# A change to a kernel

A Trainium2 kernel in raw Bass. Each change is traced through the code before it is run; then its result is given, and at the end why.

## The inputs

From the reference program:

~~~python
D_MODEL = 1024
BATCH = 1
SEQ = 1024
DEPTH = 1
DEC_BATCH = 8
DEC_SEQ = 4
PAST_LEN = 2048
PAGE_SIZE = 128
M_HEADS = 4
M_HEAD_DIM = D_MODEL // 8
D_A = M_HEADS * M_HEAD_DIM
CONV_W = 4
M_CHUNK = 128
N_HEADS = 8
HEAD_DIM = D_MODEL // 16
D_B = N_HEADS * HEAD_DIM
KV_GROUPS = 2
HEADS_PER_GROUP = N_HEADS // KV_GROUPS
KV_W = KV_GROUPS * HEAD_DIM
CMP_STRIDE = 16
CMP_BLOCK = 2 * CMP_STRIDE
SLC_BLOCK = 64
N_SELECT = 16
WINDOW = 512
Q_BLOCK = 128
D_FF = -(-8 * D_MODEL // (3 * 256)) * 256
RMS_EPS = 1e-6
NEG = -1e30
BIG = 1e30
SIZES = (2 * D_A, D_A, D_A, M_HEADS, M_HEADS, D_B, KV_W, KV_W, KV_W, KV_W, KV_W, KV_W, 3 * N_HEADS, 2 * D_MODEL)
SPLITS = tuple(int(s) for s in np.cumsum(SIZES)[:-1])
D_IN = sum(SIZES)
kernel_name = "hybrid_mlstm_nsa_decoder_step"
~~~

The reference program's inputs, by name, type and shape:

~~~text
x_prompt: float32 [1, 1024, 1024]
x_sample: float32 [8, 4, 1024]
cache_k_cmp: float32 [1, 160, 128, 2, 64]
cache_v_cmp: float32 [1, 160, 128, 2, 64]
cache_k_slc: float32 [1, 160, 128, 2, 64]
cache_v_slc: float32 [1, 160, 128, 2, 64]
state_k_win: float32 [1, 8, 512, 2, 64]
state_v_win: float32 [1, 8, 512, 2, 64]
state_conv: float32 [1, 8, 3, 1024]
state_C: float32 [1, 8, 4, 128, 128]
state_n: float32 [1, 8, 4, 128]
state_m: float32 [1, 8, 4]
page_table: int32 [8, 16]
norm_mix: float32 [1, 1024]
w_in: float32 [1, 1024, 5408]
b_in: float32 [1, 5408]
conv_w: float32 [1, 4, 1024]
conv_b: float32 [1, 1024]
cmp_pos_k: float32 [1, 32, 64]
cmp_pos_v: float32 [1, 32, 64]
cmp_proj_k: float32 [1, 64, 64]
cmp_proj_v: float32 [1, 64, 64]
m_norm: float32 [1, 512]
w_a: float32 [1, 512, 1024]
w_b: float32 [1, 512, 1024]
w_o: float32 [1, 1024, 1024]
norm_ffn: float32 [1, 1024]
w_ffn_in: float32 [1, 1024, 5632]
w_ffn_out: float32 [1, 2816, 1024]
norm_final: float32 [1024]
~~~

## The kernel

This version passes the check below. Parts that the changes do not touch are left out, as marked.

~~~python
import math
from contextlib import ExitStack
import numpy as np
import concourse.bass as bass
from concourse import mybir
F32 = mybir.dt.float32
I32 = mybir.dt.int32
F32R = mybir.dt.float32r
U32 = mybir.dt.uint32
ALU = mybir.AluOpType
ACT = mybir.ActivationFunctionType
AX = mybir.AxisListType
P = 128
DM = 1024
KD = DM // P
SEQ = 1024
NB, NT = 8, 4
NS_TOK = NB * NT
TOK = SEQ + NS_TOK
QT = SEQ // P
TT = QT + 1
PAST, PAGE = 2048, 128
MH, MD = 4, 128
DA = MH * MD
CW = 4
NH, HD, NG = 8, 64, 2
HG = NH // NG
GD = NG * HD
# ... lines 29 to 31 left out
NBLK = PAST // SBLK + 1
WIN = 512
DFF = 2816
FT = DFF // P
# ... lines 36 to 45 left out
CH = TOK // 3
NCH = TOK // CH
# ... lines 48 to 51 left out
    def __init__(self, eng, sem, start=0):
        self.eng, self.sem, self.n = eng, sem, start
# ... lines 54 to 59 left out
        for bank, cols in pieces:
# ... lines 61 to 65 left out
        for bank, cols in pieces:
# ... lines 67 to 82 left out
class Compress:
# ... lines 84 to 93 left out
        off = spare
# ... lines 95 to 114 left out
        for kv, src in enumerate((k.cmp_proj_k, k.cmp_proj_v)):
# ... lines 116 to 121 left out
    def gather(self, pool, u):
        k = self.k
        if u >= 2:
            pool.wait_ge(self.s_prod, 2 * (u - 1))
        cache = (k.cache_k_cmp, k.cache_v_cmp)[u % 2]
        pool.indirect_dma_start(
            out=self.x[u % 2][:], out_offset=None,
            in_=cache[0].rearrange("q (s j) g d -> (q s) (j g d)", j=STRIDE),
            in_offset=bass.IndirectOffsetOnAxis(ap=k.page_idx[:, u // 2:u // 2 + 1], axis=0))\
            .then_inc(self.s_x[u % 2], 16)
# ... lines 132 to 140 left out
        for kv, src in enumerate((k.o_k_cmp, k.o_v_cmp)):
# ... lines 142 to 205 left out
class ChunkGates:
# ... lines 207 to 248 left out
    def take_samples(self, dve, small):
        dve.tensor_copy(self.s_u[:], small[0:MH, SEQ:TOK])
        dve.tensor_copy(self.s_lf[:], small[32:32 + MH, SEQ:TOK]).then_inc(self.s_token, 1)
# ... lines 252 to 256 left out
        link = self.link = Chain(dve, self.s_chain)
# ... lines 258 to 273 left out
        link, k = self.link, self.k
# ... lines 275 to 290 left out
        link = self.link
# ... lines 292 to 305 left out
    def arguments(self, dve):
        link, k = self.link, self.k
# ... lines 308 to 317 left out
        dve.tensor_tensor(self.drop[:], self.start[:], last, ALU.subtract).then_inc(self.s_args, 1)
# ... lines 319 to 368 left out
        src = self.spread[0:NS_TOK, :].rearrange("p (q x) -> p q x", q=4)[:, :, 0:MH]
# ... lines 370 to 388 left out
def stage_project(k):
    nc, ps = k.nc, k.ps
    KB, NRAW, NSPLIT, LEAD = 4, 2, 3, 2
    PER = KD // KB
# ... lines 393 to 407 left out
    off = k.RING_OFF
# ... lines 409 to 415 left out
    tmp = [k.at(f"feat_tmp{i}", k.AQ_OFF + i * TOK * 4, [P, TOK]) for i in range(2)]
# ... lines 417 to 420 left out
    off = k.AT_OFF + 2 * TOK * 4
# ... lines 422 to 456 left out
        kind, i = feats[j]
# ... lines 458 to 475 left out
        kind, i = feats[j]
        if kind in ("ks", "kw"):
# ... lines 478 to 481 left out
    with nc.Block() as block:
        @block.sync
        def _(sp):
# ... lines 485 to 517 left out
            for n in range(NRAW, NBK):
                load(n)
                j, late = n // PER - 4, n % PER == 0
# ... lines 521 to 549 left out
        def _(pool):
# ... lines 551 to 569 left out
            for n in range(NBK):
                if n + LEAD < NBK:
                    split(n + LEAD)
                for u in range(2, NU):
                    if step_block[2 * (u - 2)] + 1 == n:
                        if u < NU - 1:
                            cmp.gather(pool, u)
# ... lines 577 to 579 left out
        def _(act):
# ... lines 581 to 642 left out
            def evac(j):
# ... lines 644 to 661 left out
                elif kind == "q":
# ... lines 663 to 665 left out
                    ins = act.activation(chunks(k.aq[:, i, :]), src, ACT.Identity, bias=k.cols[:, b:b + 1],
# ... lines 667 to 727 left out
        def _(dve):
# ... lines 729 to 757 left out
            for g in range(NG):
                for i in range(HG):
                    ins = dve.memset(k.q_scale[g * HD:(g + 1) * HD, i:i + 1], QSCALE / SLOPES[g * HG + i])
# ... lines 761 to 780 left out
            for kd in range(KD):
# ... lines 782 to 784 left out
                dve.scalar_tensor_tensor(hT_l[:, kd, :], src, g, hT_h[:, kd, :].bitcast(F32), ALU.mult, ALU.subtract)\
                   .then_inc(s_xl, 1)
            def convolve(i):
# ... lines 788 to 791 left out
                link(dve.tensor_scalar(out[:, 0:SEQ], buf[:, 0:SEQ], tap[CW - 1], b, ALU.mult, ALU.add))
                for t in range(1, CW):
                    link(dve.scalar_tensor_tensor(out[:, t:SEQ], buf[:, 0:SEQ - t], tap[CW - 1 - t],
                                                  out[:, t:SEQ], ALU.mult, ALU.add))
# ... lines 796 to 800 left out
                link(dve.tensor_copy(ext[:, :, CW - 1:], buf[:, SEQ:TOK].rearrange("p (b t) -> p b t", b=NB)))
                cs = out[:, SEQ:TOK].rearrange("p (b t) -> p b t", b=NB)
# ... lines 803 to 837 left out
        def _(pe):
# ... lines 839 to 873 left out
            def turn_tail(i):
# ... lines 875 to 880 left out
                pe.transpose(ps[0:CO, 6, 0:P], pre[i % 2][:, SEQ - CW + 1:TOK], k.ident[:])
# ... lines 882 to 917 left out
                if n == G0 + 20:
                    gates.spread_decay(pe)
# ... lines 920 to 925 stand in the diff
        t = k.at(name, off, shape)
        size = 4
# ... lines 928 to 933 left out
    assert off <= k.HT_OFF
    C_s = k.at("C_samples", k.RING_OFF, [P, NB * MH, V1])
    off = k.WORK_OFF
# ... lines 937 to 939 left out
    kept = [k.at("num_kept0", k.PACK_OFF, [P, QT // 2, MH, V1]), work("num_kept1", [P, QT // 2, MH, V1])]
    assert QT // 2 * MH * V1 * 4 <= k.WORK_OFF - k.PACK_OFF
# ... lines 942 to 944 left out
    den, r, tmp, shift = (work(f"ln_{name}", [P, TT, MH]) for name in ("den", "r", "tmp", "shift"))
    n_cols, n_rows = work("n_cols", [P, NB * MH + MH]), k.n_rows
# ... lines 947 to 952 stand in the diff
    near = k.HT_OFF + 2 * NG * SEQ * 4 + NG * HD * 4
    k.dist = k.at("distances", near, [P, SEQ + k.LW + k.LC])
    near += (SEQ + k.LW + k.LC) * 4
    k.has_cmp = k.at("has_block", near, [P, 1])
# ... lines 957 to 963 stand in the diff
        if n < 2 * NG:
            return k.kT[own, w, 0:SEQ], k.keys_hl[g][w][own, :], k.keys_hl[g][w][other, :]
        g = n - 2 * NG
        own, other = slice(g * HD, (g + 1) * HD), slice((1 - g) * HD, (2 - g) * HD)
        return k.kc_p[own, 0:HD], k.cmp_hl[g][own, :], k.cmp_hl[g][other, :]
# ... lines 969 to 972 left out
    s_num, s_dc, s_c, s_var, s_root = (k.sem("num_product"), k.sem("dC_product"), k.sem("C_updated"),
                                       k.sem("var_ready"), k.sem("root_ready"))
    s_hn, s_hnt, s_at, s_out, s_chain = (k.sem("hn_ready"), k.sem("hn_turned"), k.sem("aT_ready"),
                                         k.states_stored, k.sem("mlstm_chain"))
# ... lines 977 to 982 stand in the diff
        return (P if c < S else NS_TOK), slice(c * P, min((c + 1) * P, TOK))
    def heads(bank, n):
# ... lines 985 to 990 left out
    with nc.Block() as block:
# ... lines 992 to 1001 left out
        def _(pool):
# ... lines 1003 to 1010 left out
            pool.memset(k.kc_p[:, HD - 1:HD], 0.0).then_inc(s_pad, 1)
            io = dict(allow_small_or_imprecise_dtypes=True)
            def distances(c):
                if c == 0:
                    pool.iota(dist, pattern=[[1, SEQ]], base=-(SEQ - P), channel_multiplier=-1, **io)\
                        .then_inc(s_tab, 1)
                elif c == 1:
                    pool.wait_ge(s_tab, 1)
                    pool.affine_select(out=dist, in_=dist, compare_op=ALU.is_ge, fill=NEG, base=SEQ - P,
                                       pattern=[[-1, SEQ]], channel_multiplier=1)
# ... lines 1021 to 1026 left out
                elif c == 3:
                    pool.iota(dist_w, pattern=[[1, k.LW]], base=-(k.LW - P), channel_multiplier=-1, **io)\
                        .then_inc(s_tab, 1)
                elif c == 4:
                    pool.wait_ge(s_tab, 3)
                    pool.affine_select(out=dist_w, in_=dist_w, compare_op=ALU.is_ge, fill=NEG, base=WIN,
                                       pattern=[[-1, k.LW]], channel_multiplier=1).then_inc(s_tab, 1)
                elif c == 5:
                    pool.wait_ge(s_tab, 4)
                    pool.affine_select(out=dist_w, in_=dist_w, compare_op=ALU.is_ge, fill=NEG, base=0,
                                       pattern=[[1, k.LW]], channel_multiplier=-1)
# ... lines 1038 to 1042 left out
            for c in range(S):
                pool.wait_ge(s_exp, MH * (c + 1))
                if c == 4:
                    pool.wait_ge(s_num, 3)
# ... lines 1047 to 1055 left out
            pool.wait_ge(s_mask, S + 1)
            for h in range(MH):
                eh = weight[0:NS_TOK, h, 0:NS_TOK].rearrange("p (b t) -> p b t", b=NB)
# ... lines 1059 to 1064 stand in the diff
            pe.transpose(ps[:, DC, 0:NB * MH], n_in[:], k.ident[0:NB * MH, 0:NB * MH]).then_inc(s_nt, 1)
            def ahead(c):
                n, t = tokens(c)
# ... lines 1068 to 1084 left out
                for h in range(MH):
                    mm = pe.matmul(heads(ST, n)[0:n, h], k.qk[:, MH + h, t], k.qk[:, h, t], start=True, stop=True)
# ... lines 1087 to 1092 left out
            def turn_out(c, bank):
                n, _ = tokens(c)
                pe.wait_ge(s_hn, c + 1)
                for h in range(MH):
                    mm = pe.transpose(heads(bank, n)[:, h], num_of(c)[0:n, h, 0:MD], k.ident[0:n, 0:n])
                mm.then_inc(s_hnt, 1)
            ahead(0)
            for c in range(S + 1):
# ... lines 1101 to 1105 left out
                if c >= BACK:
                    turn_out(c - BACK, DC + 1)
# ... lines 1108 to 1116 left out
                for h in range(MH):
                    pe.matmul(pair(NUM, h)[0:n], wt[c % 2][0:n, h, 0:n], k.v_aug[0:n, c, h, :], start=True, stop=False)
                    if c < S:
                        mm = pe.matmul(pair(NUM, h), qi[c % 2][:, h, :], C_p[:, h, :], start=False, stop=True)
                    else:
                        for b in range(NB):
                            mm = pe.matmul(pair(NUM, h)[0:n], q_b[:, h, b * NS_TOK:(b + 1) * NS_TOK],
                                           C_s[:, b * MH + h, :], start=False, stop=(b == NB - 1))
                mm.then_inc(s_num, 1)
                if c >= BACK:
                    pe.wait_ge(s_at, c - BACK + 1)
                if c < S:
                    pe.wait_ge(s_kws, c + 1)
                    if c == 0:
                        pe.wait_ge(s_nt, 2)
                    for h in range(MH):
                        mm = pe.matmul(pair(DC, h), kws[c % 2][:, h, :], k.v_aug[:, c, h, :], start=True, stop=True)
# ... lines 1134 to 1144 stand in the diff
                        for h in range(MH):
# ... lines 1146 to 1151 stand in the diff
            pe.transpose(ps[0:NB * MH + MH, KT, 0:P], n_cols[:], k.ident[:]).then_inc(s_nt, 1)
        @block.scalar
        def _(act):
# ... lines 1155 to 1170 left out
            def keep(c):
                act.wait_ge(s_num, c + 1)
                for h in range(0, MH, 2):
                    ins = act.copy(num_of(c)[:, h:h + 2, :].rearrange("p h v -> p (h v)"), ps[:, NUM + h // 2, 0:2 * V1])
                ins.then_inc(s_kept, 1)
            def root(lot):
                c0, c1, n = lots[lot]
                act.wait_ge(s_var, lot + 1)
                act.activation(tmp[0:n, c0:c1, :], tmp[0:n, c0:c1, :], ACT.Sqrt).then_inc(s_root, 1)
            def normed(c):
                n, t = tokens(c)
                act.wait_ge(s_r, 1 if c < S // 2 else 2 if c < S else 3)
                for h in range(MH):
                    src = num_of(c)[:, h, 0:MD] if c < S else pair(NUM, h)[0:n, 0:MD]
                    ins = act.activation(num_of(c)[0:n, h, 0:MD], src, ACT.Identity, bias=shift[0:n, c, h:h + 1],
                                         scale=r[0:n, c, h:h + 1])
                ins.then_inc(s_hn, 1)
# ... lines 1188 to 1190 left out
            for c in range(S):
# ... lines 1192 to 1196 left out
                if c < 3 * NG:
# ... lines 1198 to 1200 left out
                    act.copy(h, src).then_inc(s_keys_h, 1)
# ... lines 1202 to 1228 left out
        def _(dve):
# ... lines 1230 to 1244 left out
            def weights(c):
# ... lines 1246 to 1248 left out
                dve.tensor_tensor(wt[c % 2][0:n, :, 0:n], heads(ST, n)[0:n], weight[0:n, :, 0:n], ALU.mult)\
                   .then_inc(s_wt, 1)
            def sample_states():
# ... lines 1252 to 1259 left out
                for b in range(NB):
                    dve.wait_ge(s_dc, S + b + 1)
                    for h in range(MH):
                        i = b * MH + h
# ... lines 1264 to 1270 stand in the diff
                    dve.wait_ge(s_kept, c + 1)
                else:
                    dve.wait_ge(s_num, c + 1)
                for h in range(MH):
                    src = num_of(c)[:, h] if c < S else pair(NUM, h)[0:n]
# ... lines 1276 to 1284 left out
            def scale_and_shift(lot):
                c0, c1, n = lots[lot]
                d, q, v, m = den[0:n, c0:c1], r[0:n, c0:c1], tmp[0:n, c0:c1], mv[0:n, c0:c1]
# ... lines 1288 to 1302 left out
            def gated_output(c, bank):
                n, t = tokens(c)
                dve.wait_ge(s_hnt, c + 1)
                for h in range(MH):
                    ins = dve.scalar_tensor_tensor(k.aT[:, h, t], heads(bank, n)[:, h],
                                                   k.cols[:, k.c_m_norm + h:k.c_m_norm + h + 1], k.aT[:, h, t],
                                                   ALU.mult, ALU.mult)
                ins.then_inc(s_at, 1)
            scaled_queries(0)
            weights(0)
            for c in range(S + 1):
# ... lines 1314 to 1322 left out
                if c >= BACK:
                    gated_output(c - BACK, DC + 1)
                if 1 <= c <= 3 * NG:
                    src, h, l = key_parts(c - 1)
                    dve.wait_ge(s_keys_h, c)
                    dve.tensor_tensor(l, src, h.bitcast(F32), ALU.subtract)
# ... lines 1329 to 1334 left out
class SampleTables:
    def __init__(self, k):
        self.half, self.wa = NB // 2, WIN // P
        self.rows = NH * NT
        off = k.KT_OFF
# ... lines 1340 to 1349 left out
        self.before = k.at("block_before", off, [P, NBLK, NBLK])
        off += NBLK * NBLK * 4
        assert off <= k.CMP_OFF
        off = k.ROWS_OFF
# ... lines 1354 to 1360 left out
        self.ids = col("row_id", 1, I32)
        self.ints = [col(f"row_int{i}", 1, I32) for i in range(3)]
        self.slope, self.t_of, self.b4_of, self.h_of = col("row_slope"), col("row_t"), col("row_b4"), col("row_h")
        self.head_hot, self.a_iota, self.win_mask = col("row_head", NH), col("a_iota", self.wa), col("win_mask", self.wa)
        self.tmp, self.tmp2 = col("row_tmp", 32), col("row_tmp2", 32)
        assert off <= k.ROWS_OFF + QT * R_END * 4
# ... lines 1367 to 1374 left out
    def build(self, pool):
        link = Chain(pool, self.s_pool)
        io = dict(allow_small_or_imprecise_dtypes=True)
        pool.iota(self.ids[:], pattern=[[0, 1]], base=0, channel_multiplier=1).then_inc(self.s_iota, 1)
# ... lines 1379 to 1393 left out
            v = self.token_of[:, h, :].rearrange("p (b h t) -> p b h t", b=self.half, t=NT)
            link(pool.affine_select(out=v, in_=v, compare_op=ALU.not_equal, fill=1.0, base=-NT * self.half * h,
                                    pattern=[[-NT, self.half], [0, NH], [-1, NT]], channel_multiplier=1))
# ... lines 1397 to 1403 stand in the diff
            for i in range(HG):
                ins = dve.tensor_scalar(self.q_pad[rows, :, (HG * g + i) * NT:(HG * g + i + 1) * NT],
                                        k.aq[rows, i, SEQ:TOK].rearrange("p (b t) -> p b t", b=NB),
                                        SLOPES[g * HG + i], None, ALU.mult)
        link(ins)
        link(dve.tensor_single_scalar(ints[0][:], ids[:], 3, ALU.bitwise_and))
        link(dve.tensor_copy(self.t_of[:], ints[0][:]))
        link(dve.tensor_single_scalar(ints[0][:], ids[:], 5, ALU.arith_shift_right))
        link(dve.tensor_scalar(self.b4_of[:], ints[0][:], 4.0, None, ALU.mult))
        link(dve.tensor_single_scalar(ints[1][:], ids[:], 2, ALU.arith_shift_right))
        link(dve.tensor_single_scalar(ints[1][:], ints[1][:], 7, ALU.bitwise_and))
        link(dve.tensor_copy(self.h_of[:], ints[1][:]))
        link(dve.tensor_scalar(ints[2][:], ints[1][:], -1.0, 126.0, ALU.mult, ALU.add))
# ... lines 1417 to 1422 stand in the diff
            link(dve.tensor_scalar(tmp[:], v, 0.0, None, ALU.is_ge))
            link(dve.tensor_scalar(tmp2[:], v, self.t_of[:], None, ALU.is_le))
            link(dve.tensor_tensor(tmp[:], tmp[:], tmp2[:], ALU.mult))
            link(dve.tensor_scalar(tmp2[:], v, self.slope[:], None, ALU.mult))
            link(dve.tensor_tensor(tmp2[:], tmp2[:], tmp[:], ALU.mult))
            link(dve.tensor_scalar(tmp[:], tmp[:], -1.0, BIG, ALU.add, ALU.mult))
            link(dve.tensor_tensor(v, tmp[:], tmp2[:], ALU.add))
def stage_nsa_prompt(k):
    nc, ps = k.nc, k.ps
    NCB = SEQ // STRIDE - 1
    LW = k.LW
    WT = LW // P
    SLEN = SEQ + LW + HD
    NS, NPT, NTB, LAG = 2 * HG, 4, 3, 2
# ... lines 1437 to 1449 stand in the diff
    off = k.ATTN_OFF
    pt_offs = []
# ... lines 1452 to 1456 left out
    assert k.SPARE_OFF + 8192 <= k.HT_OFF
# ... lines 1458 to 1463 left out
    assert off <= k.ROWS_OFF
    batches = [(0, qt) for qt in range(QT)] + [(1, qt) for qt in reversed(range(QT))]
    NBAT = len(batches)
    SLC, WINB, CMP = 0, 1, 2
    def own_rows(g):
        return slice(g * HD, (g + 1) * HD)
    def other_rows(g):
        return slice((1 - g) * HD, (2 - g) * HD)
    def key_tiles(qt):
        first = max(0, qt - WT + 1)
        return ([(SLC, kt, kt * P, P) for kt in range(qt + 1)]
                + [(WINB, kt, SEQ + (kt - first) * P, P) for kt in range(first, qt + 1)]
                + [(CMP, 0, SEQ + LW, NCB)])
# ... lines 1477 to 1493 left out
    s_qh, s_q, s_last = k.sem("queries_h"), k.sem("queries"), k.sem("new_keys_kept")
    s_vh, s_vl = k.sem("values_h"), k.sem("values_l")
    def value_parts(n):
        g = n % NG
        own, other = own_rows(g), other_rows(g)
        if n < 2 * NG:
            r = (R_VS, R_VW)[n // NG] + g * HD
            return k.rows[:, 0:QT, r:r + HD], v_hl[g][:, n // NG, :, own], v_hl[g][:, n // NG, :, other]
        return k.vc_p[0:NCB, own], vc_hl[g][0:NCB, own], vc_hl[g][0:NCB, other]
    with nc.Block() as block:
        @block.gpsimd
        def _(pool):
            def scale_win_cmp(b):
                m = min(batches[b][1] + 1, WT) * P
                for u in range(b * HG, (b + 1) * HG):
                    i = u % HG
                    s = s_buf[u % NS][:, SEQ:SEQ + m]
# ... lines 1511 to 1513 left out
                for u in range(b * HG, (b + 1) * HG):
                    i = u % HG
                    s = s_buf[u % NS][:, SEQ + LW:SEQ + LW + NCB]
# ... lines 1517 to 1520 left out
            for b, (g, qt) in enumerate(batches):
                own, other = own_rows(g), other_rows(g)
# ... lines 1523 to 1535 stand in the diff
                    k.sample.gather_first(k, pool)
                    pool.wait_ge(k.sample.s_rows0, 16)
                if b == NBAT - 1:
                    k.sample.build(pool)
                if b == 0:
                    pool.tensor_copy(k.kT_last[:], k.kT[:, :, SEQ:TOK]).then_inc(s_last, 1)
                    pool.wait_ge(s_last, 1)
            scale_win_cmp(NBAT - 1)
        @block.tensor
        def _(pe):
# ... lines 1546 to 1552 stand in the diff
                for a in range(0, keys, 512):
                    m = min(512, keys - a)
                    pe.matmul(ps[:, a // 512, 0:m], q_hh[b % 2][:, i, :], k.keys_hl[g][0][:, a:a + m],
                              start=True, stop=False)
                    mm = pe.matmul(ps[:, a // 512, 0:m], q_l0[b % 2][:, i, :], k.keys_hl[g][0][:, a:a + m],
                                   start=False, stop=True)
                mm.then_inc(s_a, 1)
            def scores_win_cmp(u):
# ... lines 1561 to 1565 left out
                for a in range(0, keys - first, 512):
                    m = min(512, keys - first - a)
                    ks = k.keys_hl[g][1][:, first + a:first + a + m]
                    pe.matmul(ps[:, 2 + a // 512, 0:m], q_hh[b % 2][:, i, :], ks, start=True, stop=False)
                    pe.matmul(ps[:, 2 + a // 512, 0:m], q_l0[b % 2][:, i, :], ks, start=False, stop=True)
                pe.matmul(ps[:, 3, P:P + HD], q_hh[b % 2][:, i, :], k.cmp_hl[g][:], start=True, stop=False)
                pe.matmul(ps[:, 3, P:P + HD], q_l0[b % 2][:, i, :], k.cmp_hl[g][:], start=False, stop=True)\
# ... lines 1573 to 1614 left out
        def _(act):
# ... lines 1616 to 1622 left out
            def exp_win_cmp(u):
# ... lines 1624 to 1626 left out
                for br, (a, m) in ((WINB, (SEQ, min(batches[b][1] + 1, WT) * P)), (CMP, (SEQ + LW, NCB))):
# ... lines 1628 to 1657 left out
        def _(dve):
# ... lines 1659 to 1663 left out
            def biased_slc(u):
# ... lines 1665 to 1671 left out
                dve.tensor_tensor_reduce(s_buf[u % NS][:, 0:keys], two[:, 0:keys], k.dist[:, SEQ - keys:SEQ], -SLOPES[h],
                                         -3 * NEG, ALU.add, ALU.min, top[:, u % NS, 0:1]).then_inc(s_ta, 1)
            def biased_win_cmp(u):
# ... lines 1675 to 1680 left out
                dve.tensor_tensor_reduce(s[:, SEQ:SEQ + win], two[:, 0:win], k.dist[:, SEQ + LW - win:SEQ + LW], -SLOPES[h],
                                         -3 * NEG, ALU.add, ALU.min, top[:, u % NS, 1:2])
                dve.tensor_tensor_reduce(s[:, SEQ + LW:SEQ + LW + NCB], ps[:, 3, P:P + NCB],
                                         k.dist[:, SEQ + LW + 56 - 8 * qt:][:, 0:NCB], -SLOPES[h], -3 * NEG, ALU.add, ALU.min,
# ... lines 1685 to 1708 left out
            def low_part(x):
                b, n, (_, _, _, m) = tiles[x]
                dve.wait_ge(s_ph, x + 1)
                dve.tensor_tensor(pt_l[x % NPT][0:m, :], ps[0:m, 4 + x % NTB, :], pt_h[x % NPT][0:m, :].bitcast(F32),
                                  ALU.subtract).then_inc(s_pl, 1)
            def out_sum(b):
                g, qt = batches[b]
                own = own_rows(g)
                dve.wait_ge(s_part, b + 1)
                dve.tensor_tensor(k.bT[own, :, qt * P:(qt + 1) * P], ps[own, 7, :].rearrange("p (i q) -> p i q", i=HG),
                                  part[own, :].rearrange("p (i q) -> p i q", i=HG), ALU.add).then_inc(s_out, 1)
            for n in range(3 * NG):
                src, h, l = value_parts(n)
                dve.wait_ge(s_vh, n + 1)
                dve.tensor_tensor(l, src, h.bitcast(F32), ALU.subtract).then_inc(s_vl, 1)
# ... lines 1724 to 1741 left out
def stage_nsa_samples(k):
# ... lines 1743 to 1747 left out
    SLC, SNEW, WINC, WNEW, CMP = 0, PAST, PAST + NS_TOK, PAST + NS_TOK + WIN, PAST + 2 * NS_TOK + WIN
    WA = WIN // P
    t = k.sample
    q_pad, new_bias, same, token_of, rel_c, before, rel = (t.q_pad, t.new_bias, t.same, t.token_of, t.rel_c, t.before,
                                                           t.rel)
    slope, head_hot, win_mask = t.slope, t.head_hot, t.win_mask
    GT = 512
    assert 2 * KD * GT * 4 <= k.ROWS_OFF - k.HT_OFF
    KB, NW, NBLOCK = 4, 2, 4 * KD
    k.merge_raw = [k.at(f"merge_raw{i}", k.ROWS_OFF + i * KB * 512, [P, KB, P]) for i in range(5)]
    assert 4 * KB * 512 <= PAST * 4
    w_h = [k.at(f"early_w_h{i}", k.SPARE_OFF + i * 4096, [P, KB, P], F32R) for i in range(NW)]
    w_l = [k.at(f"early_w_l{i}", k.SPARE_OFF + i * 4096 + 2048, [P, KB, P], F32R) for i in range(NW)]
    assert k.SPARE_OFF + NW * 4096 <= k.HT_OFF
    off = k.QK_OFF
    score = k.at("sample_scores", off, [P, CMP + P])
# ... lines 1764 to 1801 left out
    assert off <= k.TOP
    gt = k.at("block_gt", pt_off, [P, NBLK, NBLK])
    eq = k.at("block_eq", pt_off + (NBLK * NBLK * 4 + 31) // 32 * 32, [P, NBLK, NBLK])
    assert 2 * NBLK * NBLK * 4 + 64 <= NTILE * P * 4
# ... lines 1806 to 1828 left out
    for h in range(2):
        points.append(("cmp", h, 0, 0))
        for b in range(HALF):
            points += [("imp", h, b, 0)] * (b == 2) + [("key", h, b, n) for n in range(KLOTS)] + [("score", h, b, 0)]
# ... lines 1833 to 1835 left out
    def units_at(kind, h, b, n):
        if h == 0 and b == 0 and kind in ("cmp", "key", "score"):
# ... lines 1838 to 1840 left out
        return {"cmp": 2, "imp": 1, "key": 1, "score": 1, "soft": 6 if n else 16, "prob": 1, "value": 4, "out": 2}[kind]
# ... lines 1842 to 1847 left out
    with nc.Block() as block:
        @block.sync
        def _(sp):
# ... lines 1851 to 1878 left out
            for i, (kind, h, b, n) in enumerate(points):
                if kind in ("score", "value"):
# ... lines 1881 to 1902 left out
        def _(pool):
            def gather(n):
                h, kv, b = loads[n]
                if n >= NX:
                    pool.wait_ge(s_slc_used, n - NX + 1)
                cache = (k.cache_k_slc, k.cache_v_slc)[kv]
                pool.indirect_dma_start(
                    out=x[n % NX][:].rearrange("p j x -> p (j x)"), out_offset=None,
                    in_=cache[0].rearrange("q (s j) g d -> (q s) (j g d)", j=STRIDE),
                    in_offset=bass.IndirectOffsetOnAxis(ap=k.page_idx[:, HALF * h + b:HALF * h + b + 1], axis=0))\
                    .then_inc(s_x[n % NX], 16)
            def remainder(m):
# ... lines 1915 to 1917 left out
                pool.tensor_tensor(w_l[m % NW][:], w_raw[m % NW][:], w_h[m % NW][:].bitcast(F32), ALU.subtract)\
                    .then_inc(s_wl, 1)
            gather(1)
            pool.memset(padded[:], 0.0).then_inc(s_zero, 1)
# ... lines 1922 to 1932 stand in the diff
                        gather(used + NX)
                for m in blocks_done(i):
                    remainder(m + NW)
        @block.tensor
        def _(pe):
# ... lines 1938 to 1999 left out
            def probs(h, n):
                if n == 0:
                    pe.wait_ge(s_p, h + 1)
                turn([(score[:, c:c + m], P, m) for c, m in ptiles[4 * n:4 * n + 4]])
# ... lines 2004 to 2024 left out
            for i, (kind, h, b, n) in enumerate(points):
# ... lines 2026 to 2029 left out
                elif kind == "key":
                    keys(h, b, n)
                elif kind == "score":
# ... lines 2033 to 2072 left out
        def _(act):
# ... lines 2074 to 2080 left out
            def gate(f):
                act.wait_ge(s_wused, 2 * f + 2)
                if f >= 2:
                    act.wait_ge(s_sig_out[f % 2], 16 * (f // 2))
                act.activation(sig[f % 2][:], ps[:, 7, 0:GT], ACT.Identity,
                               bias=k.cols[:, k.c_b_mrg + f:k.c_b_mrg + f + 1]).then_inc(s_sig, 1)
# ... lines 2087 to 2093 stand in the diff
                    act.wait_ge(s_neg, 2 * h + 1)
                    act.activation(score[:, CMP:CMP + NC], score[:, CMP:CMP + NC], ACT.Exp, bias=neg_tops[:, 2:3],
                                   accum_out=sums[:, 2:3]).then_inc(s_exp, 1)
                elif kind == "key":
# ... lines 2098 to 2100 left out
                elif kind == "soft" and n:
                    act.wait_ge(s_neg, 2 * h + 2)
                    act.activation(score[:, SLC:SNEW + NS_TOK], score[:, SLC:SNEW + NS_TOK], ACT.Exp,
                                   bias=neg_tops[:, 0:1], accum_out=sums[:, 0:1])
                    act.activation(score[:, WINC:WNEW + NS_TOK], score[:, WINC:WNEW + NS_TOK], ACT.Exp,
# ... lines 2106 to 2113 left out
        def _(dve):
# ... lines 2115 to 2117 left out
            for h in range(2):
                dve.wait_ge(s_cmp_scores, 2 * h + 2)
                s_c = score[:, CMP:CMP + NC]
# ... lines 2121 to 2141 left out
                other = imp[:].unsqueeze(1).to_broadcast([P, NBLK, NBLK])
                own = imp[:].unsqueeze(2).to_broadcast([P, NBLK, NBLK])
                dve.tensor_tensor(gt[:], other, own, ALU.is_gt)
                link(dve.tensor_tensor(eq[:], other, own, ALU.is_equal))
                link(dve.tensor_tensor(eq[:], eq[:], before[:], ALU.mult))
                link(dve.tensor_tensor(gt[:], gt[:], eq[:], ALU.add))
                dve.tensor_reduce(rank[:], gt[:], AX.X, ALU.add).then_inc(s_ranked, 1)
                dve.wait_ge(s_ranked, h + 1)
# ... lines 2150 to 2155 stand in the diff
                    ins = dve.scalar_tensor_tensor(score[:, cs], rel[:, cs], slope[:], ps[:, c, :], ALU.mult, ALU.add)
                dve.tensor_tensor(score[:, SNEW:SNEW + NS_TOK], ps[:, 5, 0:NS_TOK], new_bias[:, h, :], ALU.add)
                dve.scalar_tensor_tensor(score[:, WINC:WNEW], rel_w[:], slope[:], ps[:, 4, :], ALU.mult, ALU.add)
                link(dve.tensor_tensor(score[:, WNEW:WNEW + NS_TOK], ps[:, 5, NS_TOK:2 * NS_TOK], new_bias[:, h, :],
                                       ALU.add))
                by_block = score[:, SLC:SNEW].rearrange("p (j b r) -> p j b r", j=STRIDE, r=SBLK // STRIDE)
# ... lines 2162 to 2164 left out
                first = score[:, WINC:WNEW].rearrange("p (a n) -> p a n", a=WA)[:, :, 0]
                link(dve.tensor_tensor(first, first, win_mask[:], ALU.add))
                dve.tensor_reduce(tops[:, 0:1], score[:, SLC:SNEW + NS_TOK], AX.X, ALU.max)
                link(dve.tensor_reduce(tops[:, 1:2], score[:, WINC:WNEW + NS_TOK], AX.X, ALU.max))
# ... lines 2169 to 2172 left out
                dve.tensor_scalar(score[:, SLC:SNEW + NS_TOK], score[:, SLC:SNEW + NS_TOK], factor[:, 0:1], None, ALU.mult)
                dve.tensor_scalar(score[:, WINC:WNEW + NS_TOK], score[:, WINC:WNEW + NS_TOK], factor[:, 1:2], None,
# ... lines 2175 to 2180 left out
                for g in range(NG):
                    rows = slice(g * HD, (g + 1) * HD)
                    src = ps[rows, 4, 0:R * HALF].rearrange("p (b g i t) -> p b g i t", b=HALF, g=NG, i=HG)[:, :, g]
                    t0 = SEQ + h * HALF * NT
# ... lines 2185 to 2187 left out
def stage_merge(k):
# ... lines 2189 to 2195 left out
    assert free + act_bytes <= k.VA_OFF
    a_l, a_h = k.at("aT_l", k.AT_OFF, [P, MH, TOK], F32R), k.at("aT_h", k.VA_OFF + act_bytes, [P, MH, TOK], F32R)
    assert k.VA_OFF + 2 * act_bytes <= k.AT_OFF
    off = k.QK_OFF
# ... lines 2200 to 2209 left out
    assert off <= k.TOP
    off = k.SPARE2_OFF
    sig = [k.at(f"merge_sigmoid{i}", off + i * TOK * 4, [P, TOK]) for i in range(2)]
    tmp = k.at("merge_product", off + 2 * TOK * 4, [P, NCH, CH])
    assert off + 3 * TOK * 4 <= k.HB_OFF
    k.ffn_raw = [k.at(f"ffn_raw{i}", k.ROWS_OFF + i * KD * 512, [P, KD, P]) for i in range(FFN_RAW)]
    k.s_ffn_raw = [k.sem(f"ffn_raw_full{i}") for i in range(FFN_RAW)]
    off = k.ROWS_OFF + FFN_RAW * KD * 512
    x_rows = k.at("x_rows", off, [P, 2, TT, DM // 4])
    off += 2 * TT * DM
    HT = TOK // 2
# ... lines 2221 to 2223 left out
    assert k.H2_OFF + 2 * KD * HT * 4 <= k.QK_OFF and k.SPARE2_OFF + 3 * TOK * 4 <= k.HB_OFF
# ... lines 2225 to 2236 left out
    for n, (src, _, _) in enumerate(blocks):
# ... lines 2238 to 2257 left out
    with nc.Block() as block:
        @block.sync
        def _(sp):
# ... lines 2261 to 2263 left out
            for n, (src, kt, f) in enumerate(blocks):
# ... lines 2265 to 2270 left out
                if src == "b":
                    for g in range(NG):
                        sp.dma_start(slot[g * HD:(g + 1) * HD], w_b[g, :, :, cols]).then_inc(full, 16)
# ... lines 2274 to 2286 left out
        def _(pool):
            for f in range(KD):
                pool.wait_ge(s_mul, 2 * (f + 1))
                pool.tensor_tensor(y[:, f, :], y[:, f, :], flat(tmp), ALU.add).then_inc(s_y, 1)
# ... lines 2291 to 2369 left out
        def _(dve):
            def split(n):
# ... lines 2372 to 2374 left out
                dve.tensor_tensor(w_l[n % NSPLIT][:], raw[n % NRAW][:], w_h[n % NSPLIT][:].bitcast(F32), ALU.subtract)\
                   .then_inc(s_l, 1)
            def split_operand(src, h, l, kd, n):
                dve.wait_ge(s_xh, n + 1)
                dve.tensor_tensor(l[:, kd, :], src[:, kd, :], h[:, kd, :].bitcast(F32), ALU.subtract).then_inc(s_xl, 1)
# ... lines 2380 to 2383 left out
            for n, (src, _, f) in enumerate(blocks[:NM]):
# ... lines 2385 to 2388 left out
                if src in "ab":
# ... lines 2390 to 2394 left out
                    else:
                        if f:
                            dve.wait_ge(s_y, f)
                        dst = tmp[:]
                    dve.tensor_tensor(dst, sig[part][:].rearrange("p (c n) -> p c n", c=NCH), banks(product[n]), ALU.mult)\
                       .then_inc(s_mul, 1)
            def h2_low(f):
                dve.wait_ge(s_h2h, f + 1)
                dve.scalar_tensor_tensor(k.h2[1][:, f, :], k.x1[:, f, 0:HT],
                                         k.cols[:, k.c_norm_ffn + f:k.c_norm_ffn + f + 1],
                                         k.h2[0][:, f, :].bitcast(F32), ALU.mult, ALU.subtract)
# ... lines 2406 to 2456 left out
def stage_ffn(k):
    nc, ps = k.nc, k.ps
    HT = TOK // 2
# ... lines 2460 to 2464 left out
    FL = 3
    off = k.ROWS_OFF + NRAW * KB * 512
# ... lines 2467 to 2470 left out
    assert off + FL * HT * 4 <= k.H2_OFF
    off = act_off = k.H2_OFF + 2 * KD * HT * 4
    act_h = k.at("act_h", off, [P, FT, HT], F32R)
    act_l_rest = k.at("act_l_rest", off + FT * HT * 4, [P, FT - FL, HT], F32R)
    assert off + (2 * FT - FL) * HT * 4 <= k.TOP
    def act_low(f):
        return act_l_first[:, f, :] if f < FL else act_l_rest[:, f - FL, :]
    off = k.SPARE2_OFF + TOK * 4
# ... lines 2479 to 2483 left out
    assert off + 64 <= k.HT_OFF
# ... lines 2485 to 2501 left out
    late = [act_off + (FT - 4) * HT * 4, act_off + (2 * FT - FL - 4) * HT * 4]
    e_rows = [k.at(f"early_rows{i}", late[i], [P, DM]) for i in range(2)]
# ... lines 2504 to 2511 left out
        return t if hf and src in ("gate", "up") and f >= at and (f - at) % 2 == 0 and t < EARLY else None
    def turned(t):
        bank = 4 * (t0_f(t) % 2) + 2
# ... lines 2515 to 2525 left out
    with nc.Block() as block:
# ... lines 2527 to 2544 left out
        def _(pool):
# ... lines 2546 to 2548 left out
            for hf in range(2):
                for kd in range(KD if hf else 0):
                    u = kd
                    pool.wait_ge(s_h2h, u + 1)
                    pool.tensor_tensor(h2_l[:, kd, :], h2[u % 2][:], h2_h[:, kd, :].bitcast(F32), ALU.subtract)\
                        .then_inc(s_h2b, 1)
                for f in range(FT):
                    u = FT * hf + f
                    pool.wait_ge(s_ah, u + 1)
                    pool.tensor_tensor(act_low(f), gu[u % 2][:], act_h[:, f, :].bitcast(F32), ALU.subtract)\
                        .then_inc(s_al, 1)
        @block.scalar
        def _(act):
# ... lines 2562 to 2579 left out
            for n, (hf, src, kt, m, f) in enumerate(blocks):
# ... lines 2581 to 2583 left out
                if t is not None and src == "gate":
# ... lines 2585 to 2587 left out
                if t is not None and src == "gate":
# ... lines 2589 to 2595 left out
                if src == "gate":
# ... lines 2597 to 2610 left out
                    if t is not None:
# ... lines 2612 to 2614 left out
                elif src == "up":
                    t = early_tile(hf, src, f, 2)
                    if t is not None:
# ... lines 2618 to 2625 left out
        def _(dve):
            def split(n):
# ... lines 2628 to 2631 left out
                dve.tensor_tensor(w_l[n % NSPLIT][:, 0:m, :], raw[n % NRAW][:, 0:m, :],
                                  w_h[n % NSPLIT][:, 0:m, :].bitcast(F32), ALU.subtract).then_inc(s_l, 1)
# ... lines 2634 to 2653 left out
            for n, (hf, src, kt, m, f) in enumerate(blocks):
# ... lines 2655 to 2663 left out
                if src == "up":
# ... lines 2665 to 2671 left out
                    if t is not None:
# ... lines 2673 to 2680 left out
                elif early_tile(hf, src, f, 2) is not None:
# ... lines 2682 to 2694 left out
        def _(pe):
            for n, (hf, src, kt0, m, f) in enumerate(blocks):
# ... lines 2697 to 2718 left out
                if t is not None and src == "up":
# ... lines 2720 to 2733 left out
                if t is not None and src == "up":
# ... lines 2735 to 2739 left out
def stage_final(k):
    nc, ps = k.nc, k.ps
    NX, T0 = TOK // XT, TOK // 2 // XT
    off = k.ROWS_OFF
# ... lines 2744 to 2754 left out
    with nc.Block() as block:
        @block.sync
        def _(sp):
            sp.dma_start(weight[:], k.norm_final.partition_broadcast(P)).then_inc(s_w, 16)
            n_out = [0] * 3
            for t in range(T0, NX):
                sp.wait_ge(s_y, t - T0 + 1)
                a, b = t * XT, (t + 1) * XT
                m = max(0, min(b, SEQ) - a)
# ... lines 2764 to 2810 left out
class Kit:
# ... lines 2812 to 2814 left out
    def at(self, name, offset, shape, dtype=F32):
        return self.nc.alloc_sbuf_tensor_at(name, shape, dtype, offset=self.BASE + offset)
    def sb(self, name, shape, dtype=F32):
# ... lines 2818 to 2822 left out
        assert self.low <= self.HT_OFF
        return t
    def sem(self, name):
        s = self.nc.alloc_semaphore(name)
        self.stage_sems.append(s)
        return s
# ... lines 2829 to 2836 left out
    AQ_OFF = VA_OFF + (TT * MH * (MD + 1) * 4 + 31) // 32 * 32
    AT_OFF = AQ_OFF + HG * TOK * 4
    QK_OFF = AT_OFF + MH * TOK * 4
    RING_OFF = QK_OFF + 8 * TOK * 4
    PACK_OFF = RING_OFF + NB * MH * (MD + 1) * 4
    WORK_OFF = PACK_OFF + 2 * TOK * 4
    CMP_OFF = KT_OFF + 2 * TOK * 4
    CMP_END = QK_OFF + (HD + GD) * 4
    TOP = 229376 - 16512 - 32
    LW, LC = (WIN // P + 1) * P, 120
STAGES = [stage_project, stage_mlstm, stage_nsa_prompt,
          stage_nsa_samples, stage_merge, stage_ffn, stage_final]
def build(nc, ins, outs):
    with ExitStack() as ctx:
# ... lines 2851 to 2858 left out
        k.ps = ctx.enter_context(nc.psum_tensor("banks", [P, 8, 512], F32))
# ... lines 2860 to 2870 left out
        k.kc_p, k.vc_p = k.sb("kcT_prompt", [P, HD]), k.sb("vc_prompt", [P, GD])
# ... lines 2872 to 2879 left out
        assert k.HB_OFF + 2 * KD * (TOK - 512) * 4 <= k.ROWS_OFF
# ... lines 2881 to 2886 left out
        k.aq = k.at("nsa_qT", k.AQ_OFF, [P, HG, TOK])
# ... lines 2888 to 2890 left out
        k.bT = k.at("nsa_outT", k.VA_OFF, [P, HG, TOK])
        k.x1 = k.at("x1T", k.HT_OFF, [P, KD, TOK])
        k.rs = k.at("x1_rstd", k.SPARE2_OFF, [P, TOK])
# ... lines 2894 to 2900 stand in the diff
        "conv_w", "conv_b", "cmp_pos_k", "cmp_pos_v", "cmp_proj_k", "cmp_proj_v", "m_norm", "w_a", "w_b", "w_o",
        "norm_ffn", "w_ffn_in", "w_ffn_out", "norm_final"]
_OUTS = [(1, SEQ, DM), (NB, NT, DM)]
for _ in range(4):
    _OUTS += [(1, 1, SEQ, NG, HD), (1, NB, NT, NG, HD)]
for _ in range(2):
    _OUTS += [(1, 1, WIN, NG, HD), (1, NB, WIN, NG, HD)]
# ... lines 2908 to 2925 left out
~~~

## The check

Each version is built for the chip and then run in the instruction-level simulator with its race detector on. The run must end, and the outputs must be finite and agree with the reference within bounds. A version can fail by a data race, a semaphore race, a deadlock, NaN or inf, wrong values, a read of memory that it has not written, or a refusal by the build. The simulator fills memory that was never written with NaN and refuses most reads of bytes that still belong to an earlier tile.

## Change 1, to the kernel above

~~~diff
--- before.py
+++ after.py
@@ -920,6 +920,16 @@
 def stage_mlstm(k):
     nc, ps = k.nc, k.ps
     V1 = MD + 1
+    def first_queries(pool):
+        src = k.aq[:, :, 0:P]
+        pool.wait_ge(s_hnt, QT // 2)
+        pool.wait_ge(s_num, QT)
+        pool.memset(k.q_l0[0][HD:].bitcast(F32), 0.0)
+        pool.tensor_copy(k.q_hh[0][HD:], src[0:HD])
+        pool.tensor_copy(k.q_hh[0][0:HD], src[0:HD]).then_inc(s_q0, 1)
+        pool.wait_ge(s_q0, 1)
+        pool.tensor_tensor(k.q_l0[0][0:HD], src[0:HD], k.q_hh[0][0:HD].bitcast(F32), ALU.subtract).then_inc(s_q0, 1)
+        pool.wait_ge(s_q0, 2)
     off = k.SPARE_OFF
     def work(name, shape):
         nonlocal off
@@ -947,6 +957,10 @@
     n_in = work("n_in", [NB * MH, P])
     block_of, ws_b = work("in_sample", [NS_TOK, NB]), work("ws_by_sample", [NS_TOK, NB, MH])
     assert off <= k.TOP
+    k.Q_OFF = k.CMP_END + 2 * HG * (SEQ + k.LW + HD) * 4
+    assert k.PACK_OFF <= k.Q_OFF and k.Q_OFF + 4096 <= k.WORK_OFF + 2048
+    k.q_hh = [k.at(f"queries_hh{i}", k.Q_OFF + i * 4096, [P, HG, P], F32R) for i in range(2)]
+    k.q_l0 = [k.at(f"queries_l0{i}", k.Q_OFF + i * 4096 + 2048, [P, HG, P], F32R) for i in range(2)]
     k.keys_hl = [[k.at(f"keys_hl{g}{w}", k.HT_OFF + (2 * g + w) * SEQ * 4, [P, SEQ], F32R) for w in range(2)]
                  for g in range(NG)]
     k.cmp_hl = [k.at(f"cmp_keys_hl{g}", k.HT_OFF + 2 * NG * SEQ * 4 + g * HD * 4, [P, HD], F32R) for g in range(NG)]
@@ -957,7 +971,7 @@
     k.ATTN_OFF = near + 32
     dist, dist_w, dist_c = (k.dist[:, a:a + m] for a, m in ((0, SEQ), (SEQ, k.LW), (SEQ + k.LW, k.LC)))
     s_tab, s_pad = k.sem("distances"), k.sem("cmp_keys_padded")
-    s_keys_h = k.sem("keys_h_ready")
+    s_keys_h, s_q0 = k.sem("keys_h_ready"), k.sem("first_queries")
     def key_parts(n):
         g, w = n // 2 % NG, n % 2
         own, other = slice(g * HD, (g + 1) * HD), slice((1 - g) * HD, (2 - g) * HD)
@@ -977,6 +991,7 @@
     s_kept, s_r, s_ws = k.sem("num_kept"), k.sem("ln_scale_ready"), k.sem("sample_weights")
     s_nt, s_nr, s_cp_out = k.sem("n_turned"), k.sem("n_rows_ready"), k.sem("C_prompt_stored")
     BCM, BCI, ST, KT, NUM, DC = 0, 1, 2, 3, 4, 6
+    LATE = (ST, NUM)
     S = QT
     BACK = S // 2 + 1
     def tokens(c):
@@ -1059,6 +1074,7 @@
                 ins = pool.affine_select(out=eh, in_=eh, compare_op=ALU.is_ge, fill=0.0, base=0,
                                          pattern=[[-NT, NB], [0, NT]], channel_multiplier=1)
             ins.then_inc(s_mask, 1)
+            first_queries(pool)
         @block.tensor
         def _(pe):
             pe.wait_ge(n_n, 16)
@@ -1134,11 +1150,6 @@
                     mm.then_inc(s_dc, 1)
                 else:
                     for b in range(NB):
-                        if b <= BACK - 1:
-                            late = S - BACK + 1 + b
-                            if b:
-                                pe.wait_ge(s_at, late)
-                            turn_out(late, ST)
                         pe.wait_ge(s_kws, c + b + 1)
                         if b > 1:
                             pe.wait_ge(s_c, MH * (S + b - 1))
@@ -1146,6 +1157,13 @@
                             mm = pe.matmul(pair((DC, BCM)[b % 2], h), kws[b % 2][0:n, h, :], k.v_aug[0:n, c, h, :],
                                            start=True, stop=True)
                         mm.then_inc(s_dc, 1)
+                        if b < BACK:
+                            late = S - BACK + 1 + b
+                            if b == 1:
+                                pe.wait_ge(s_hn, S + 1)
+                            if b > 1:
+                                pe.wait_ge(s_at, late - 1)
+                            turn_out(late, LATE[b % 2])
             pe.wait_ge(s_c, MH * (S + NB))
             pe.wait_ge(s_at, S + 1)
             pe.wait_ge(s_nt, 3)
@@ -1264,7 +1282,7 @@
                         dve.scalar_tensor_tensor(C_s[:, i, :], C_s[:, i, :], k.decay[:, h, QT + b:QT + b + 1],
                                                  pair((DC, BCM)[b % 2], h), ALU.mult, ALU.add).then_inc(s_c, 1)
                     if b < BACK:
-                        gated_output(S - BACK + 1 + b, ST)
+                        gated_output(S - BACK + 1 + b, LATE[b % 2])
             def statistics(c):
                 n, t = tokens(c)
                 if c < S:
@@ -1397,7 +1415,7 @@
         link(pool.affine_select(out=self.before[:], in_=self.before[:], compare_op=ALU.is_ge, fill=1.0, base=0,
                                 pattern=[[-1, NBLK], [1, NBLK]], channel_multiplier=0))
     def fill_rows(self, k, dve, link):
-        ids, ints, tmp, tmp2 = self.ids, self.ints, self.tmp, self.tmp2
+        ids, ints = self.ids, self.ints
         dve.wait_ge(self.s_iota, 5)
         for g in range(NG):
             rows = slice(g * HD, (g + 1) * HD)
@@ -1417,6 +1435,8 @@
         link(dve.tensor_single_scalar(self.slope[:].bitcast(I32), ints[2][:], 23, ALU.logical_shift_left))
         link(dve.tensor_scalar(self.head_hot[:], self.head_hot[:], self.h_of[:], None, ALU.is_equal))
         link(dve.tensor_scalar(self.win_mask[:], self.a_iota[:], self.t_of[:], NEG, ALU.is_lt, ALU.mult))
+    def fill_bias(self, dve, link):
+        tmp, tmp2 = self.tmp, self.tmp2
         for h in range(2):
             v = self.new_bias[:, h, :]
             link(dve.tensor_scalar(v, v, self.b4_of[:], None, ALU.subtract))
@@ -1437,13 +1457,13 @@
     off = k.CMP_END
     s_buf = [k.at(f"scores{i}", off + i * SLEN * 4, [P, SLEN]) for i in range(NS)]
     off += NS * SLEN * 4
+    assert off == k.Q_OFF
+    q_hh, q_l0 = k.q_hh, k.q_l0
+    off += 2 * 4096
     v_hl = [k.at(f"values_hl{g}", off + g * 2 * QT * P * 4, [P, 2, QT, P], F32R) for g in range(NG)]
     off += NG * 2 * QT * P * 4
     vc_hl = [k.at(f"cmp_values_hl{g}", off + g * P * 4, [P, P], F32R) for g in range(NG)]
     off += NG * P * 4
-    q_hh = [k.at(f"queries_hh{i}", off + i * 4096, [P, HG, P], F32R) for i in range(2)]
-    q_l0 = [k.at(f"queries_l0{i}", off + i * 4096 + 2048, [P, HG, P], F32R) for i in range(2)]
-    off += 2 * 4096
     part = k.at("out_part", off, [P, HG * P])
     off += HG * P * 4
     assert off <= k.TOP
@@ -1523,13 +1543,15 @@
                 src = k.aq[own, :, qt * P:(qt + 1) * P]
                 if b >= 2:
                     pool.wait_ge(s_b, HG * (b - 1))
-                pool.tensor_copy(q_hh[b % 2][own], src).then_inc(s_qh, 1)
-                if b % QT < 2:
-                    pool.memset(q_l0[b % 2][other].bitcast(F32), 0.0)
-                pool.tensor_copy(q_hh[b % 2][other], src).then_inc(s_qh, 1)
-                pool.wait_ge(s_qh, 2 * (b + 1))
-                pool.tensor_tensor(q_l0[b % 2][own], src, q_hh[b % 2][own].bitcast(F32), ALU.subtract).then_inc(s_q, 1)
-                pool.wait_ge(s_q, b + 1)
+                if b:
+                    pool.tensor_copy(q_hh[b % 2][own], src).then_inc(s_qh, 1)
+                    if b % QT < 2:
+                        pool.memset(q_l0[b % 2][other].bitcast(F32), 0.0)
+                    pool.tensor_copy(q_hh[b % 2][other], src).then_inc(s_qh, 1)
+                    pool.wait_ge(s_qh, 2 * b)
+                    pool.tensor_tensor(q_l0[b % 2][own], src, q_hh[b % 2][own].bitcast(F32), ALU.subtract)\
+                        .then_inc(s_q, 1)
+                    pool.wait_ge(s_q, b)
                 if b:
                     scale_win_cmp(b - 1)
                 if b == QT + 1:
@@ -1546,7 +1568,8 @@
             def scores_slc(u):
                 b, i = u // HG, u % HG
                 g, qt = batches[b]
-                pe.wait_ge(s_q, b + 1)
+                if b:
+                    pe.wait_ge(s_q, b)
                 if u:
                     pe.wait_ge(s_ta, u)
                 keys = (qt + 1) * P
@@ -1922,11 +1945,11 @@
             pool.iota(rel_w[:], pattern=[[1, WA], [WA, P]], base=-WIN, channel_multiplier=0,
                       allow_small_or_imprecise_dtypes=True).then_inc(s_tables, 1)
             for i, (kind, h, b, n) in enumerate(points):
-                if (kind, h, b, n) == ("key", 0, 0, 2):
+                if (kind, h, b, n) == ("score", 0, 0, 0):
+                    gather(2)
+                    gather(3)
                     remainder(0)
                     remainder(1)
-                    gather(2)
-                    gather(3)
                 if kind in ("score", "value"):
                     used = 2 * HALF * h + HALF * (kind == "value") + b
                     if used + NX < len(loads):
@@ -2087,7 +2110,7 @@
                 act.wait_ge(s_sig, f + 1)
                 act.dma_start(k.gate_copy[f], sig[f % 2][:]).then_inc(s_sig_out[f % 2], 16)
             for i, (kind, h, b, n) in enumerate(points):
-                if (kind, h, b, n) == ("key", 0, 0, 2):
+                if (kind, h, b, n) == ("score", 0, 0, 0):
                     high_part(0)
                     high_part(1)
                 if kind == "cmp":
@@ -2150,6 +2173,8 @@
                 link(dve.tensor_scalar(drop[:], rank[:], float(NSEL) - 0.5, NEG, ALU.is_ge, ALU.mult))
                 for n in range(IMP + 1, HALF * KLOTS + 1):
                     evacuate(dve, dve.tensor_copy, 1, h, n)
+                if h == 0:
+                    t.fill_bias(dve, link)
                 dve.wait_ge(s_scores, HALF * (h + 1))
                 for c in range(PAST // 512):
                     cs = slice(c * 512, (c + 1) * 512)
@@ -2894,7 +2919,7 @@
         with nc.allow_non_contiguous_dma(reason="small vectors and states"):
             for stage in STAGES:
                 stage(k)
-                if stage in (stage_mlstm, stage_nsa_samples):
+                if stage is stage_mlstm:
                     k.end_sems()
 _INS = ["x_prompt", "x_sample", "cache_k_cmp", "cache_v_cmp", "cache_k_slc", "cache_v_slc", "state_k_win",
         "state_v_win", "state_conv", "state_C", "state_n", "state_m", "page_table", "norm_mix", "w_in", "b_in",
~~~

### Trace

1. Hunks in order.
 - `first_queries` on pool writes `q_hh[0]` and `q_l0[0]`, with waits on `s_hnt`, `s_num`, `s_q0`.
 - `k.Q_OFF`, an assert of two conditions and the query buffers are added in `stage_mlstm`; `s_q0` is added.
 - `LATE = (ST, NUM)` gives the late transposes banks 2 and 4.
 - Pool calls `first_queries` last. PE moves `turn_out` behind the dC matmuls with new waits, and DVE reads `LATE[b % 2]`.
 - `fill_bias` splits from `fill_rows`.
 - The prompt layout puts queries before `v_hl`. Batch 0 is skipped, so the `s_qh` and `s_q` counts drop by one batch.
 - In the samples stage `gather(2)`, `gather(3)`, `remainder` and `high_part` move to the first "score" point. DVE calls `fill_bias` at h = 0.
 - `end_sems` now runs only after `stage_mlstm`.

2. Addresses relative to QK_OFF. LW = 640, so one score row is 1024+640+64 = 1728 floats = 6912 bytes, and eight are 55296. CMP_END is 768, so Q_OFF = 56064. RING is 33792, PACK is 33792+16512 = 50304, WORK is 50304+8448 = 58752. The assert reads 50304 <= 56064 and 56064+4096 = 60160 <= 60800. Both hold. In the prompt stage `assert off == k.Q_OFF` also gives 768+55296. The total there is unchanged, since the 8192 bytes only move.

3. What lies under `q_hh[0]` and `q_l0[0]` (56064..60160)? `num_kept0` takes 50304..58560, four slots of 2064 bytes. The queries cover the end of slot 2, all of slot 3, and then the first 1408 bytes of the work area. PE reads the kept slots in `turn_out`. With BACK = 5, c = 5..8 turn chunks 0..3, each adding one to `s_hnt`, so `s_hnt >= 4` says chunks 0..3 are read if `num_of` fills by halves, as the three lots (below S//2, below S, S) suggest. The definition of `num_of` is left out. A sample chunk kept in slot 0 would end at 52368, below 56064.

4. Which work tensor owns 58752..60160? Three lines before `kept` are left out. The bound of WORK_OFF+2048 matches one [P, MH, P] fp32... 4*128*4 = 2048 bytes, the shape of `qi[0]`. `qi` is read only for c < S, and `s_num >= 8` covers chunk 7's matmuls. If `wt[0]` stood there, c = 8 would still read it. The printed lines do not decide this; the wait value is what `qi` would need.

5. Contents for batch 0 (g = 0, own = 0:64). Old: both halves of `q_hh` from `aq[0:64]`, `q_l0` upper half zero, lower half the difference. New: the same four writes. `s_q0` reaches 1 after the copy to rows 0:64, the wait precedes the subtraction that reads those rows, and the last wait is for 2. The upper half is not read on pool. GpSimd operands are all SBUF, so its lack of PSUM access is respected. `aq` comes from the earlier stage.

6. Prompt counts. b = 1: two increments of `s_qh`, wait for 2*1; `s_q` becomes 1 and PE waits for 1. b = 15: 30 and 15. b = 8 uses slot 0 with g = 1, and `8 % 8 < 2` clears the other half; b = 9 clears slot 1, and b = 1 clears slot 1 for g = 0. Batch 2 still waits `s_b >= HG`. The counts agree.

7. PE at c = 8, banks. b = 0: dC matmul, then `turn_out(4, ST)`. ST's last reader is the `wt` multiply, which precedes the numerator matmuls of chunk 8. b = 1: matmul, wait `s_hn >= 9`, `turn_out(5, NUM)`. NUM bank 4 holds chunk 8's numerator, read by DVE statistics and by ScalarE `normed(8)`. `s_r >= 3` orders `normed(8)` behind the statistics, so both readers are finished. The Trainium skill's PSUM page says two engines on one bank and quadrant collide; this wait keeps them apart. b = 2: late = 6, `s_at >= 5`, ST free of chunk 4. b = 3: `s_at >= 6`, NUM free of chunk 5. b = 4: `s_at >= 7`, ST free of chunk 6. DVE uses the same alternation.

8. Can the new wait at b = 1 close a cycle? DVE at b = 0 waits `s_dc >= 9`, issued before the turn, then `gated_output(4)` needs `s_hnt >= 5`, issued at b = 0. At b = 1 DVE needs `s_dc >= 10`, which PE issues before waiting on `s_hn`. The printed loop of `sample_states` contains no scale step, and the old `turn_out(8)` was needed inside it, so `scale_and_shift(2)` comes before that loop. PE's wait needs ScalarE to reach `normed(8)`. If ScalarE made `kws` for b = 4 first, that would need matmul b = 2, behind the wait. The ScalarE order is left out; the printed side shows no cycle.

9. Pool in the same stage: its two new waits need chunk 3 turned and chunk 7 summed, both independent of pool after `s_mask`. No engine waits on `s_q0`, so a cycle through it is impossible.

10. `fill_bias`: does `new_bias` have a reader before it? Its printed readers are the two score additions, after `fill_bias` at h = 0, which fills both halves. Each operation is linked, the last included. `slope`, `t_of` and `b4_of` come from `fill_rows` in the earlier stage. `slope` stays live in samples anyway; `b4_of`, `t_of` and the temporaries now must survive to h = 0. `merge_raw[0..3]` span 8192 bytes, the size of `rel`, which is live at that time. The load of `merge_raw[4]` is not printed. No printed write reaches the columns earlier.

11. Samples order. Load 0 and load 1 are already started, and loads 2 and 3 are for later b, so the key points at b = 0 need neither. At score (0,0,0) pool issues 2 and 3 before `gather(used + NX)`, keeping numeric order. Both `high_part` and `remainder` move to the same point, so neither half waits on the other's later work. `units_at` treats h = 0, b = 0 separately; the value it returns there is left out.

12. `end_sems`: semaphores of prompt through final now stay allocated together. The Trainium skill gives 256 per core; the printed names in those stages are far fewer, and fresh semaphores need no clear.

13. Weighing: no printed line yields a certain fault. The riskiest access is PE's transpose into NUM at b = 1, closed by `pe.wait_ge(s_hn, S + 1)`. Next is the early write over `num_kept0` and the first work tensor, closed by the two waits if the layout is as step 4 infers. The remaining risk is a hidden owner of those bytes (race) or ScalarE's order (deadlock). The forecast is a pass.

Verdict before the run: it passes the check (chance of passing: 77 in 100).

### Result

The version passed the check. It also gave the right result on a Trainium2 chip.

## Why change 1 passed

A near version failed with a data race:

~~~text
PsumBankConflict: PSUM bank conflict (core 0): PE WRITE(banks) and the earlier DVE READ(banks) both use PSUM bank 4, partitions 0-31, and nothing orders them: the earlier instruction is DVE instruction #455 and engine PE is only synchronized with DVE instructions through #451.
Prior Instruction I-5124 : DVE TensorCopy out=[dt.float32@ln_den_4075_set+33:[[36, 32], [1, 1]]] in=[dt.float32@banks_set+2305:[[4096, 32], [1, 1]]] 
[cut]
~~~

From that version to this one:

~~~diff
--- before.py
+++ after.py
@@ -1151,9 +1151,4 @@
                 else:
                     for b in range(NB):
-                        if b <= BACK - 1:
-                            late = S - BACK + 1 + b
-                            if b > 1:
-                                pe.wait_ge(s_at, late - 1)
-                            turn_out(late, LATE[b % 2])
                         pe.wait_ge(s_kws, c + b + 1)
                         if b > 1:
@@ -1163,4 +1158,11 @@
                                            start=True, stop=True)
                         mm.then_inc(s_dc, 1)
+                        if b < BACK:
+                            late = S - BACK + 1 + b
+                            if b == 1:
+                                pe.wait_ge(s_hn, S + 1)
+                            if b > 1:
+                                pe.wait_ge(s_at, late - 1)
+                            turn_out(late, LATE[b % 2])
             pe.wait_ge(s_c, MH * (S + NB))
             pe.wait_ge(s_at, S + 1)
~~~

The place most likely to break is the new bank choice `LATE = (ST, NUM)`. At `b == 1` PE transposes chunk 5 into bank 4, where chunk 8's numerator was just summed. The kernel before the change sent all late transposes to `ST`, so it never reused that bank here.

Two engines still read the numerator. DVE `statistics(8)` reads `pair(NUM, h)`, and ScalarE `normed(8)` reads it after `act.wait_ge(s_r, ... 3)`. The line `pe.wait_ge(s_hn, S + 1)` asks for 9 increments of `s_hn`. The ninth comes from `normed(8)`, which waits for the third lot's scale, computed by DVE from those statistics. The wait therefore covers both readers.

The near version had no such wait at `b == 1`: its only extra wait was `s_at`, for `b > 1`. Its message names a PE write against DVE `TensorCopy` #455 into `ln_den`, with PE synchronized only through #451. The source `banks_set+2305` is 2048 + 129 + 128, counted from zero: the column after head 1's 128 numerator columns in bank 4, which is its den column. The target `ln_den` offset 33 = 8 * 4 + 1 agrees: chunk 8, head 1. The move behind the dC matmuls likely serves to start them before the wait; that is not run separately.

The deciding rule is the PSUM page's, and the message's: no unordered accesses by two engines to one bank and quadrant.

The trace in hindsight. The forecast was right. Step 7 decided it: it found the reuse of bank 4 and closed it with `s_hn >= 9` through `s_r >= 3`. Step 9 is false in "No engine waits on `s_q0`": pool itself waits on it for 1 and for 2, each after its own increment, so no cycle follows. Step 4 guessed the owner of the first work bytes, step 3 the layout of `num_of`, step 8 the ScalarE order, step 11 the load table, and step 12 the semaphore count, all from left-out lines. The pass settles the doubts of steps 4 and 8 for the simulator, and the chip run gave the right result. No second fault was named.

To carry over. When a change sends a transpose to a PSUM bank that held an accumulated result, list every engine still reading that result and check that the wait before the first reuse covers all of them.
